# A change to a kernel

A Trainium2 kernel in raw Bass. Each change is traced through the code before it is run; then its result is given, and at the end why.

## The inputs

From the reference program:

~~~python
D_MODEL = 1024
BATCH = 1
SEQ = 128
DEPTH = 1
DEC_BATCH = 1
DEC_SEQ = 512
PAST_LEN = 128
GRID_W = 64
HG_HEADS = 4
HG_DK = 128
HG_DV = 128
HG_CHUNK = 64
DA_HEADS = 4
DA_DQK = 64
DA_DV = 2 * DA_DQK
Q_BLOCK = 128
N_EXPERTS = 16
EC_CAPACITY = 2
D_FF_EXPERT = 1024
ROPE_BASE = 10000.0
EPS = 1e-6
HG_W = HG_HEADS * HG_DK
HG_WV = HG_HEADS * HG_DV
DA_WQK = DA_HEADS * 2 * DA_DQK
DA_WV = DA_HEADS * DA_DV
SPLIT_SIZES = (HG_W, HG_W, HG_W, HG_WV, HG_WV, DA_WQK, DA_WQK, DA_WV, 2 * D_MODEL)
N_IN = sum(SPLIT_SIZES)
kernel_name = 'hybrid_hgrn2_diffattn_ec_moe_diffusion_step'
_drawn_inputs = setup_inputs
def setup_inputs(seed: int = 0) -> dict:
    key = jax.random.key(seed)
    ks = jax.random.split(key, 26)
    def nrm(k, shape, s):
        return jax.random.normal(k, shape, jnp.float32) * s
    D = D_MODEL
    return {
        'x_prompt': nrm(ks[0], (BATCH, SEQ, D), 1.0),
        'x_sample': nrm(ks[1], (DEC_BATCH, DEC_SEQ, D), 1.0),
        'cache_k': nrm(ks[2], (DEC_BATCH, DEPTH, PAST_LEN, DA_HEADS, 2, DA_DQK), 1.0),
        'cache_v': nrm(ks[3], (DEC_BATCH, DEPTH, PAST_LEN, DA_HEADS, DA_DV), 1.0),
        'state_hgrn': nrm(ks[4], (DEC_BATCH, DEPTH, 2, HG_HEADS, HG_DK, HG_DV), 0.5),
        'c': nrm(ks[5], (DEC_BATCH, D), 1.0),
        'c_ctx': nrm(ks[6], (D,), 1.0),
        'norm1_w': 1.0 + nrm(ks[7], (DEPTH, D), 0.02),
        'norm2_w': 1.0 + nrm(ks[8], (DEPTH, D), 0.02),
        'w_mod': nrm(ks[9], (DEPTH, D, 6 * D), 0.5 * D ** -0.5),
        'b_mod': nrm(ks[10], (DEPTH, 6 * D), 0.02),
        'w_in': nrm(ks[11], (DEPTH, D, N_IN), D ** -0.5),
        'b_gate': nrm(ks[12], (DEPTH, 2 * D), 0.02),
        'hgrn_lb_logits': nrm(ks[13], (2, DEPTH + 1, HG_W), 0.1),
        'hgrn_norm_w': 1.0 + nrm(ks[14], (DEPTH, HG_HEADS, HG_DV), 0.02),
        'qk_norm_w': 1.0 + nrm(ks[15], (DEPTH, 2, DA_DQK), 0.02),
        'diff_lambda': nrm(ks[16], (DEPTH, 4, DA_DQK), 0.1),
        'diff_subln_w': 1.0 + nrm(ks[17], (DEPTH, DA_DV), 0.02),
        'w_branch_hgrn': nrm(ks[18], (DEPTH, HG_WV, D), HG_WV ** -0.5),
        'w_branch_attn': nrm(ks[19], (DEPTH, DA_WV, D), DA_WV ** -0.5),
        'w_out': nrm(ks[20], (DEPTH, D, D), D ** -0.5),
        'router_w': nrm(ks[21], (DEPTH, D, N_EXPERTS), D ** -0.5),
        'w_exp_gate': nrm(ks[22], (DEPTH, N_EXPERTS, D, D_FF_EXPERT), D ** -0.5),
        'w_exp_up': nrm(ks[23], (DEPTH, N_EXPERTS, D, D_FF_EXPERT), D ** -0.5),
        'w_exp_down': nrm(ks[24], (DEPTH, N_EXPERTS, D_FF_EXPERT, D), D_FF_EXPERT ** -0.5),
    }
def setup_inputs(seed=0):
    import zlib
    import numpy as np
    out = dict(_drawn_inputs(seed))
    spreads = {}
    factors = {'cache_k': 3.467,
     'cache_v': 2.863,
     'state_hgrn': 8.0,
     'norm1_w': 3.01,
     'norm2_w': 8.0,
     'b_gate': 8.0,
     'hgrn_norm_w': 8.0,
     'qk_norm_w': 2.776,
     'diff_lambda': 7.664,
     'diff_subln_w': 25.076}
    for name, (base, spread) in spreads.items():
        noise = np.random.default_rng([zlib.crc32(name.encode()), seed]).standard_normal(out[name].shape)
        drawn = base * np.exp(spread * noise) if base else spread * noise
        out[name] = jnp.asarray(drawn.astype(out[name].dtype))
    for name, factor in factors.items():
        out[name] = (out[name] * factor).astype(out[name].dtype)
    return out
~~~

## The kernel

This version passes the check below. Parts that the changes do not touch are left out, as marked.

~~~python
from contextlib import ExitStack
import concourse.bass as bass
from concourse import mybir
F32 = mybir.dt.float32
F32R = mybir.dt.float32r
U32 = mybir.dt.uint32
I32 = mybir.dt.int32
ALU = mybir.AluOpType
ACT = mybir.ActivationFunctionType
AX_X = mybir.AxisListType.X
P = 128
D = 1024
KD = D // P
NCTX, NLAT, NPAST = 128, 512, 128
T = NCTX + NLAT
NT = T // P
H = 4
DQK = 64
NE = 16
CAP_LAT, CAP_CTX = 2 * NLAT // NE, 2 * NCTX // NE
CAP = CAP_LAT + CAP_CTX
EPS = 1e-6
SCALE = DQK ** -0.5
LAM_INIT = 0.2
LEVELS = 7
C_HQ, C_FF, C_FB, C_HI, C_HG, C_DQ, C_DK, C_DV, C_GL = (512 * i for i in range(9))
TOK = [C_DQ, C_DK, C_DV, C_HI, C_HG]
K_ID, K_MASK, K_RESET, K_SEL, K_COS, K_SIN = 0, 128, 128 + 14 * 64, 1664, 2048, 2304
K_N = K_SIN + 256
K_COLS = 245
def fused_step(nc, A, outs):
    y_prompt, y_sample, new_k, new_v, new_state = outs
    xn_rows = nc.dram_tensor("xn_rows", (T, D), F32, kind="Internal").ap()
    y_rows = nc.dram_tensor("y_rows", (T, D), F32, kind="Internal").ap()
    w_in, w_mod = A["w_in"][0], A["w_mod"][0]
    x_tile = [A["x_prompt"][0]] + [A["x_sample"][0, i * P:(i + 1) * P, :] for i in range(4)]
    with ExitStack() as ctx:
        def sem(name):
            return ctx.enter_context(nc.semaphore(name))
        N_ARENA = 30680
        arena = ctx.enter_context(nc.sbuf_tensor("arena", [P, N_ARENA], F32))[:, :]
        top = [0]
        def take(n):
            a = arena[:, top[0]:top[0] + n]
            top[0] += n
            assert top[0] <= N_ARENA, (top[0], N_ARENA)
            return a
        NRAW = 3
        raw = [take(2048) for _ in range(NRAW)]
        o_x = top[0]
        X = take(12544)
# ... lines 52 to 62 left out
        ident = const[:, K_ID:K_ID + 128]
# ... lines 64 to 69 left out
        def col(n):
            at[0] += n
            return cols[:, at[0] - n:at[0]]
# ... lines 73 to 103 left out
        def part(base, n):
            return X[:, base:base + n]
# ... lines 106 to 121 left out
        QB = part(11264, 1280).rearrange("p (d t) -> p d t", d=2)
# ... lines 123 to 127 left out
        E = [part(4480, 1280).rearrange("p (d t) -> p d t", d=2), part(5760, 1280).rearrange("p (d t) -> p d t", d=2)]
        KS = [part(b, 1280).rearrange("p (d t) -> p d t", d=2) for b in (7040, 11264)]
        QC = [part(b, 640).rearrange("p (d t) -> p d t", d=2) for b in (8320, 10624)]
        attn = part(8960, 640)
        SC = part(9600, 768).rearrange("p (d j e) -> p d j e", d=2, j=3)
        SO = part(10368, 256).rearrange("p (d e) -> p d e", d=2)
# ... lines 134 to 137 left out
        x1 = part(0, 5120).rearrange("p (i n) -> p i n", i=NT)
# ... lines 139 to 148 left out
        m0 = o_vso + 2560
        wctx = arena[:, m0:m0 + 128]
        vals = arena[:, m0 + 128:m0 + 208]
        idxf = arena[:, m0 + 208:m0 + 288]
        idxu = arena[:, m0 + 288:m0 + 368].bitcast(U32)
        gT = arena[:, m0 + 368:m0 + 384]
        iT = arena[:, m0 + 384:m0 + 400].bitcast(U32)
        gcur = arena[:, m0 + 400:m0 + 402]
        icur = arena[:, m0 + 402:m0 + 404].bitcast(U32)
        iscat = arena[:, m0 + 404:m0 + 405].bitcast(U32)
        A2f = arena[:, m0 + 512:m0 + 1152].rearrange("p (k t) -> p k t", k=KD)
        B2f = arena[:, m0 + 1152:m0 + 1792].rearrange("p (k t) -> p k t", k=KD)
        G2 = arena[:, m0 + 1792:m0 + 2816]
        xg = arena[:, m0 + 2816:m0 + 3840]
        aa = arena[:, m0 + 3840:m0 + 4864]
        assert 4864 <= 5120
        G2s = G2
        NRE = 6
        eraw = [part(0, 2048), part(2048, 2048), part(4096, 2048)] + raw
        ye = part(6144, 1024)
        xgt = part(7168, 640)
        xgt3 = xgt.rearrange("p (k t) -> p k t", k=KD)
        NHL = 3
        Wh = [ctx.enter_context(nc.sbuf_tensor(f"w_hi{s}", [P, 2048], F32R))[:, :] for s in range(NHL)]
        Wl = [ctx.enter_context(nc.sbuf_tensor(f"w_lo{s}", [P, 2048], F32R))[:, :] for s in range(NHL)]
        act_hi = ctx.enter_context(nc.sbuf_tensor("act_hi", [P, KD, T], F32R))[:, :, :]
        act_lo = ctx.enter_context(nc.sbuf_tensor("act_lo", [P, KD, T], F32R))[:, :, :]
        brow = arena[:, o_vso + 2048:o_vso + 2560]
        yq = [v_hg, arena[:, o_vso + 2560:o_vso + 5120].rearrange("p (i n) -> p i n", i=NT)]
        kctx = yq[1][:, 0, :]
        xh, xl = (w[:, 0, :].rearrange("p (k t) -> p k t", k=KD) for w in (act_hi, act_lo))
        ah, al = (w[:, 1, :].rearrange("p (k t) -> p k t", k=KD) for w in (act_hi, act_lo))
        PS = ctx.enter_context(nc.psum_tensor("ps", [P, 4096], F32))[:, :]
        def pair(n):
            return PS[:, 1024 * n:1024 * n + 1024]
        def bank(b):
            return PS[:, 512 * b:512 * b + 512]
        xpsum = pair(3).rearrange("p (k t) -> p k t", k=KD)[:, :, 0:CAP]
        def as2(a):
            return a.rearrange("p (b t) -> p b t", b=2)[:, :, 0:320]
        def halves(a):
            return a.rearrange("p (b t) -> p b t", b=2)
# ... lines 191 to 193 left out
        USE = {}
        def use(key, pr, units=2, beside=0):
            assert key not in USE
            USE[key] = (pr, ledger[pr] - beside, ledger[pr] + units, units)
            ledger[pr] += units
        PIECES, RAWNO, SPLITNO, RELEASE = [], {}, {}, {}
        def piece(key, srcs, split=True):
            RAWNO[key] = len(PIECES)
            if split:
                SPLITNO[key] = len(SPLITNO)
            PIECES.append((key, srcs, split))
        def rows(w, c0, n, k0, k):
            return w[k0 * P:(k0 + k) * P, c0:c0 + n].rearrange("(k p) n -> p k n", p=P)
        def mod_pieces(j):
            for s in range(2):
                piece(("mod", j, s), [(0, 512, 4, rows(w_mod, 512 * j, 512, 4 * s, 4))], split=False)
        ITER = [(h, i) for h in range(H) for i in range(NT)]
        NI = len(ITER)
        STEPS = []
# ... lines 213 to 227 left out
        def head_pieces(h):
            piece(("f", h), [(0, 128, 8, rows(w_in, C_FF + 128 * h, 128, 0, 8)), (1024, 128, 8, rows(w_in, C_FB + 128 * h, 128, 0, 8))])
            piece(("q", h), [(0, 128, 8, rows(w_in, C_HQ + 128 * h, 128, 0, 8))])
        def gl_piece(c):
            piece(("gl", c), [(0, 256, 8, rows(w_in, C_GL + 256 * c, 256, 0, 8))])
# ... lines 233 to 250 left out
        def projections(h):
            return [("pf", h, 0, 0), ("pf", h, 0, 1), ("pf", h, 1, 0), ("pf", h, 1, 1), ("pq", h, 0), ("pq", h, 1)]
# ... lines 253 to 277 left out
        LATE = [4, 5, 10, 11]
# ... lines 279 to 298 left out
        def modpair(j):
            return 3 if 6 <= j < 10 else 2
        for st in STEPS:
# ... lines 302 to 357 left out
            elif k == "top":
                use(("gi",), 3)
        def filled(eng, key):
            eng.wait_ge(full[USE[key][0]], USE[key][2])
        def release(ins, key):
            return ins.then_inc(free[USE[key][0]], USE[key][3])
        def begin(pe, key):
            if USE[key][1]:
                pe.wait_ge(free[USE[key][0]], USE[key][1])
        def wrote(ins, key):
            return ins.then_inc(full[USE[key][0]], USE[key][3])
        s_small = sem("s_small")
# ... lines 370 to 390 left out
            sem(n) for n in ("s_x1in", "s_x1", "s_sq2", "s_r2", "s_xn2", "s_h2", "s_rm", "s_re", "s_aff"))
        s_xrow = [sem("s_xrow0"), sem("s_xrow1")]
        s_gi, s_gt, s_kc = sem("s_gi"), sem("s_gt"), sem("s_kc")
        s_nk, s_nv, s_st, s_yrow, s_yout = (sem(n) for n in ("s_nk", "s_nv", "s_st", "s_yrow", "s_yout"))
        s_st0, s_go = sem("s_st0"), sem("s_go")
        s_brow, s_brow11, s_lbt, s_scan = sem("s_brow"), sem("s_brow11"), sem("s_lbt"), sem("s_scan")
        s_icq, s_xgm, s_rt, s_ebl2, s_tbl = (sem(n) for n in ("s_icq", "s_xgm", "s_rt", "s_ebl2", "s_tbl"))
        s_er = [sem(f"s_er{s}") for s in range(NRE)]
        s_eh, s_el, s_eu = sem("s_eh"), sem("s_el"), sem("s_eu")
        s_icp, s_gath, s_xgT, s_xgf, s_xgh, s_xgl = (sem(n) for n in ("s_icp", "s_gath", "s_xgT", "s_xgf", "s_xgh", "s_xgl"))
        s_gt_e, s_up, s_dn, s_silu, s_a, s_aT, s_afc, s_ahi, s_alo, s_y, s_scat, s_gcp = (sem(n) for n in (
            "s_gt_e", "s_up", "s_dn", "s_silu", "s_a", "s_aT", "s_afc", "s_ahi", "s_alo", "s_y", "s_scat", "s_gcp"))
# ... lines 403 to 435 left out
        def landed(eng, key):
            eng.wait_ge(s_raw[RAWNO[key] % NRAW], rawfill[key])
        def rawv(key):
            return raw[RAWNO[key] % NRAW]
        def hl(key):
            s = SPLITNO[key] % NHL
            return Wh[s], Wl[s]
        SPLITS = [k for k, _, sp in PIECES if sp]
        AHEAD = 2
        before = {}
# ... lines 446 to 469 left out
        def width(key):
            return 1024 if key[0] == "q" else 2048
        block = ctx.enter_context(nc.Block())
        @block.sync
        def _(sp):
# ... lines 475 to 483 left out
            def load(n):
                key, srcs, split = PIECES[n]
                if n >= NRAW:
                    old = PIECES[n - NRAW][0]
                    if old in SPLITNO:
                        sp.wait_ge(s_lo, SPLITNO[old] + 1)
                    else:
                        sp.wait_ge(*used[old])
                for off, cols, k, src in srcs:
                    dst = raw[n % NRAW][:, off:off + cols * k].rearrange("p (k n) -> p k n", k=k)
                    sp.dma_start(dst, src).then_inc(s_raw[n % NRAW], 16)
            def load_x(i):
                if i >= 2:
                    filled(sp, ("xT", i - 2))
                sp.dma_start(xt[i % 2], x_tile[i]).then_inc(s_x[i % 2], 16)
            def load_brow(j):
                sp.dma_start((brow11 if j == 11 else brow)[0:1, :], A["b_mod"][0:1, 512 * j:512 * j + 512]).then_inc(s_brow11 if j == 11 else s_brow, 16)
# ... lines 501 to 512 left out
            for n in range(8, len(PIECES) - 1):
                if n == out_at["nk"]:
                    sp.wait_ge(s_qr, 2 * NT)
                    sp.dma_start(new_k[0, 0].rearrange("t h m d -> t (h m d)"), kctx).then_inc(s_nk, 16)
                    for d in range(2):
                        sp.dma_start(state0[:, d], A["state_hgrn"][0, 0, d].rearrange("h k e -> k h e")).then_inc(s_st0, 16)
                if n == out_at["nv"]:
                    sp.wait_ge(free[USE[("tok", 2, 0)][0]], USE[("tok", 2, 0)][2])
                    sp.dma_start(new_v[0, 0].rearrange("t h d -> t (h d)"), vd[:, 0, :]).then_inc(s_nv, 16)
                if n in (RAWNO[("gl", 2)], RAWNO[("gl", 4)]):
                    filled(sp, ("o", H - 1) if n == RAWNO[("gl", 2)] else ("g1", 4, 1))
                    load_brow(4 if n == RAWNO[("gl", 2)] else 5)
                load(n)
                if n == RAWNO[("out", 0, 0)]:
                    sp.wait_ge(s_mg, 8)
                    for i in range(NT):
                        sp.dma_start(x1[:, i, :], x_tile[i]).then_inc(s_x1in, 16)
                    sp.dma_start(router, A["router_w"][0].rearrange("(k p) e -> p k e", p=P)).then_inc(s_x1in, 16)
            filled(sp, ("g1", 5, 1))
            load_brow(10)
            load_brow(11)
            for i in range(NT):
                sp.wait_ge(s_x1, NT + i + 1)
                sp.dma_start(y_rows[i * P:(i + 1) * P, :], x1[:, i, :]).then_inc(s_yrow, 16)
            for i in range(NT):
                sp.wait_ge(s_xn2, i + 1)
                sp.dma_start(xn_rows[i * P:(i + 1) * P, :], xn2[i % 2]).then_inc(s_xrow[i % 2], 16)
            load(len(PIECES) - 1)
            wg, wu, wd = (A[n][0] for n in ("w_exp_gate", "w_exp_up", "w_exp_down"))
            def epiece(w, e, k, slot):
                src = w[bass.ds(e, 1), bass.ts(k, 2 * P), :].rearrange("a (k p) n -> p (a k) n", p=P)
                sp.dma_start(eraw[slot].rearrange("p (k n) -> p k n", k=2), src).then_inc(s_er[slot], 16)
            sp.wait_ge(s_yrow, 16 * NT)
            sp.wait_ge(s_xn2, NT)
            sp.wait_ge(s_sq2, NT)
            for n in range(8):
# ... lines 549 to 551 left out
                if n >= NRE:
                    sp.wait_ge(s_el, n - NRE + 1)
                epiece(wg if n < 4 else wu, 0, n % 4, n % NRE)
            with sp.Fori(1, NE) as e:
                for j in range(12):
                    sp.wait_ge(s_el, e * 12 + (j - 4 - NRE + 1))
                    if j < 4:
                        epiece(wg, e, j, (j + 2) % NRE)
# ... lines 560 to 563 left out
            for j in range(4):
                sp.wait_ge(s_el, 188 + j - NRE + 1)
                epiece(wd, NE - 1, j, (188 + j) % NRE)
            sp.wait_ge(s_scat, 16 * NE)
            sp.dma_start(y_prompt[0], y_rows[0:NCTX, :]).then_inc(s_yout, 16)
            sp.dma_start(y_sample[0], y_rows[NCTX:T, :]).then_inc(s_yout, 16)
            sp.wait_ge(s_nk, 16)
            sp.wait_ge(s_nv, 16)
            sp.wait_ge(s_st, 16 * H)
            sp.wait_ge(s_yout, 32)
        @block.gpsimd
        def _(pool):
            g = nc.gpsimd
            chain = [0]
            def link(ins):
                chain[0] += 1
                ins.then_inc(s_pool, 1)
                pool.wait_ge(s_pool, chain[0])
            g.memset(negh, -0.5).then_inc(s_neg, 1)
            pool.wait_ge(s_neg, 1)
            def rroot(out, ss, n, sig, w):
                link(g.tensor_scalar(out, ss, 1.0 / n, EPS, ALU.mult, ALU.add))
                g.tensor_tensor(out, out, negh[:, 0:w], ALU.pow).then_inc(sig, 1)
            for i in range(NT):
                pool.wait_ge(s_sq1, i + 1)
                rroot(rs1[:, i:i + 1], ss1[:, i:i + 1], D, s_r1, 1)
            for n in range(2 * NT):
                pool.wait_ge(s_rdq, n + 1)
                rroot(rsq[:, n, :], ssq[:, n, :], DQK, s_rq, 8)
            for n in range(NI):
                pool.wait_ge(s_sqo, n + 1)
                if n:
                    pool.wait_ge(s_onb, n)
                rroot(rso, sso, P, s_ro, 1)
            for h in range(H):
                pool.wait_ge(s_so, 2 * (h + 1))
                pool.dma_start(new_state[0, 0, :, h].rearrange("d k e -> k d e"), SO).then_inc(s_st, 16)
                pool.wait_ge(s_rd5, h + 1)
                rroot(rs5, ss5, P, s_r5, 5)
            for i in range(NT):
                pool.wait_ge(s_sq2, i + 1)
                rroot(rs2[:, i:i + 1], ss2[:, i:i + 1], D, s_r2, 1)
            pool.wait_ge(s_gt, 2)
            for s in range(2):
                pool.wait_ge(s_xrow[s], 16 * (3 - s))
            pool.wait_ge(s_yrow, 16 * NT)
            def fetch():
                g.indirect_dma_start(out=xg[0:CAP, :], out_offset=None, in_=xn_rows,
                                     in_offset=bass.IndirectOffsetOnAxis(ap=icur[0:CAP, 0:1], axis=0)).then_inc(s_gath, 16)
            def gather(e):
                pool.wait_ge(s_xgT, e)
                g.tensor_copy(icur[0:CAP, 0:1], iT[0:CAP, bass.ds(e, 1)]).then_inc(s_icp, 1)
                pool.wait_ge(s_icp, e + 1)
                pool.sem_inc(s_go, 1)
                fetch()
            def scatter(e):
                g.tensor_copy(iscat[0:CAP, 0:1], iT[0:CAP, bass.ds(e, 1)]).then_inc(s_icq, 1)
                pool.wait_ge(s_icq, e + 1)
                pool.wait_ge(s_y, e + 1)
                pool.sem_inc(s_go, 1)
                g.indirect_dma_start(out=y_rows, out_offset=bass.IndirectOffsetOnAxis(ap=iscat[0:CAP, 0:1], axis=0),
                                     in_=ye[0:CAP, :], in_offset=None, compute_op=ALU.add).then_inc(s_scat, 16)
                pool.wait_ge(s_scat, 16 * e + 16)
            g.tensor_copy(icur[0:CAP, 0:1], iT[0:CAP, 0:1]).then_inc(s_icp, 1)
            pool.wait_ge(s_icp, 1)
            fetch()
            gather(1)
            gather(2)
            with pool.Fori(2, NE - 1) as e:
                gather(e + 1)
                scatter(e - 2)
            for e in range(NE - 3, NE):
                scatter(e)
        @block.scalar
        def _(act):
            a = nc.scalar
            act.wait_ge(s_small, 32)
            a.activation(cond, condf, ACT.Silu).then_inc(s_cond, 1)
            def square_x(t):
                act.wait_ge(s_x[t % 2], 16 * (t // 2 + 1))
                if t:
                    act.wait_ge(s_sq1, t)
                a.activation(sq1, xt[t % 2], ACT.Square, accum_out=ss1[:, t:t + 1]).then_inc(s_sq1, 1)
# ... lines 647 to 649 left out
            def hi(key):
                n, w = SPLITNO[key], width(key)
                landed(act, key)
                if n >= NHL:
                    act.wait_ge(*used[SPLITS[n - NHL]])
                a.activation(hl(key)[0][:, 0:w], rawv(key)[:, 0:w], ACT.Copy).then_inc(s_hi, 1)
            def evac(dst, key, func=ACT.Copy, src=None, **kw):
                filled(act, key)
                release(a.activation(dst, src, func, **kw), key)
            def da_exp(n):
                h, i = ITER[n]
                nk = 640 if i else 128
                act.wait_ge(s_nm, n + 1)
                for m in range(2):
                    filled(act, ("s", n, m))
                    release(a.activation(pm[n % 2][m][:, 0:nk], pair(m)[:, 0:nk], ACT.Exp, scale=SCALE,
                                         bias=nm[n % 2][:, m:m + 1], accum_out=zz[n % 2][:, m:m + 1]), ("s", n, m))
            for n, st in enumerate(STEPS):
# ... lines 668 to 772 left out
                elif k == "mrg":
                    if st[1] == 0:
                        filled(act, ("gl", 15))
                        filled(act, ("gl", 14))
                        for c in range(8):
                            a.activation(act_hi[:, c, :], (oh, oa)[c // 4][:, c % 4, :], ACT.Copy).then_inc(s_oth, 1)
                    if st[1] == 7:
                        filled(act, ("my", 7))
                        filled(act, ("my", 6))
                        act.wait_ge(s_mg, 8)
                        for c in range(8):
                            a.activation(act_hi[:, c, :], mg[:, c, :], ACT.Copy).then_inc(s_mgh, 1)
                elif k == "h2T":
                    if st[1] == 0:
                        for t in range(NT):
                            act.wait_ge(s_x1, NT + t + 1)
                            if t:
                                act.wait_ge(s_sq2, t)
                            a.activation(sq2, x1[:, t, :], ACT.Square, accum_out=ss2[:, t:t + 1]).then_inc(s_sq2, 1)
                    if st[1] == NT:
                        act.wait_ge(s_rm, 1)
                        a.activation(aff, aff, ACT.Exp).then_inc(s_re, 1)
                        evac(affT[0:NE, :], ("affT",), src=pair(1)[0:NE, 0:T])
            def xhi(e):
                act.wait_ge(s_xgf, e + 1)
                a.activation(xh, xgt3, ACT.Copy).then_inc(s_xgh, 1)
            def ahi(e):
                act.wait_ge(s_aT, e + 1)
                a.activation(ah, xpsum, ACT.Copy).then_inc(s_ahi, 1)
            def silu(e):
                act.wait_ge(s_eu, e * 12)
                act.wait_ge(s_aT, e)
                a.activation(aa[0:CAP, :], pair(0)[0:CAP, :], ACT.Silu).then_inc(s_silu, 1)
            def body(e, last=False):
                for j in range(12):
                    ehi_at(e, j)
                    if j == 3:
                        ahi(e - 1)
                    if j == 7:
                        silu(e)
                    if j == 10 and not last:
                        xhi(e + 1)
            def ehi_at(e, j):
                act.wait_ge(s_er[(j + 2) % NRE], (e * 2 + (j - 4) // 6 + 1) * 16)
                act.wait_ge(s_eu, e * 12 + (j - 6))
                a.activation(Wh[(j + 2) % NHL], eraw[(j + 2) % NRE], ACT.Copy).then_inc(s_eh, 1)
            xhi(0)
            for n in range(8):
                act.wait_ge(s_er[n % NRE], 16 * (n // NRE + 1))
                if n >= NHL:
                    act.wait_ge(s_eu, n - 2)
                a.activation(Wh[n % NHL], eraw[n % NRE], ACT.Copy).then_inc(s_eh, 1)
            act.wait_ge(s_eu, 4)
            a.activation(aa[0:CAP, :], pair(0)[0:CAP, :], ACT.Silu).then_inc(s_silu, 1)
            xhi(1)
            body(1)
            with act.Fori(2, NE - 1) as e:
                body(e)
            body(NE - 1, last=True)
            for n in range(188, 192):
                act.wait_ge(s_er[n % NRE], 16 * (n // NRE + 1))
                act.wait_ge(s_eu, n - 2)
                a.activation(Wh[n % NHL], eraw[n % NRE], ACT.Copy).then_inc(s_eh, 1)
                if n == 188:
                    ahi(NE - 1)
        @block.vector
        def _(dve):
            v = nc.vector
            chain = [0]
            def link(ins):
                chain[0] += 1
                ins.then_inc(s_v, 1)
                dve.wait_ge(s_v, chain[0])
            count = {}
            def own(sig):
                count[sig.name] = count.get(sig.name, 0) + 1
                dve.wait_ge(sig, count[sig.name])
            def read(key):
                dve.wait_ge(free[USE[key][0]], USE[key][2])
            def lo(key):
                n, w = SPLITNO[key], width(key)
                dve.wait_ge(s_hi, n + 1)
                h_, l_ = hl(key)
                v.tensor_tensor(l_[:, 0:w], rawv(key)[:, 0:w], h_[:, 0:w].bitcast(F32), ALU.subtract).then_inc(s_lo, 1)
            def norm_x(t):
                dve.wait_ge(s_r1, t + 1)
                v.tensor_scalar(xt[t % 2], xt[t % 2], rs1[:, t:t + 1], None, ALU.mult).then_inc(s_xn, 1)
                own(s_xn)
            def norm_x2(t):
                dve.wait_ge(s_r2, t + 1)
                if t >= 2:
                    dve.wait_ge(s_xrow[t % 2], 16 * (t // 2))
                v.tensor_scalar(xn2[t % 2], x1[:, t, :], rs2[:, t:t + 1], None, ALU.mult).then_inc(s_xn2, 1)
                own(s_xn2)
            def sum_q(g, i):
                dve.wait_ge(s_sqq, 5 * g + i + 1)
                v.tensor_reduce(ssq[:, 5 * g + i, :], sqq.rearrange("p (g e) -> p g e", g=8), AX_X, ALU.add).then_inc(s_rdq, 1)
                own(s_rdq)
# ... lines 871 to 895 left out
            def da_max(n):
                nk = 640 if ITER[n][1] else 128
                for m in range(2):
                    filled(dve, ("s", n, m))
                    link(v.tensor_reduce(mx[:, m:m + 1], pair(m)[:, 0:nk], AX_X, ALU.max))
                v.tensor_scalar(nm[n % 2], mx, -SCALE, None, ALU.mult).then_inc(s_nm, 1)
                own(s_nm)
            def da_comb(n):
                nk = 640 if ITER[n][1] else 128
                dve.wait_ge(free[1], USE[("s", n, 1)][2])
                dve.wait_ge(free[0], USE[("s", n, 0)][2])
                z, r = zz[n % 2], rz[n % 3]
                link(v.reciprocal(r, z))
                link(v.scalar_tensor_tensor(out=mix, in0=r[:, 1:2], scalar=z[:, 0:1], in1=lam[:, 0:1], op0=ALU.mult, op1=ALU.mult))
                p0, p1 = (q[:, 0:nk] for q in pm[n % 2])
                v.scalar_tensor_tensor(out=p0, in0=p1, scalar=mix, in1=p0, op0=ALU.mult, op1=ALU.add).then_inc(s_A, 1)
                own(s_A)
            def da_norm(n):
                dve.wait_ge(s_ro, n + 1)
                if n:
                    dve.wait_ge(s_oaT, n)
                v.tensor_scalar(onb, bank(6)[:, 0:P], rso, rz[n % 3][:, 0:1], ALU.mult, ALU.mult).then_inc(s_onb, 1)
                own(s_onb)
            def blocks(a, lv):
                return a.rearrange("p (g b) -> p g b", b=128 >> lv)
            def part_of(a, lv, second):
                half = 64 >> lv
                b = blocks(a, lv)
                return b[:, :, half:2 * half] if second else b[:, :, 0:half]
            def sub(h, lv):
                half = 64 >> lv
                e = E[lv % 2]
                shape = [P, NT * 64 // half, half]
                f, b = blocks(bb[:, 0, :], lv), blocks(bb[:, 1, :], lv)
                rf = f[:, :, half - 1:half].broadcast_to(shape)
                rb = b[:, :, half:half + 1].broadcast_to(shape)
                link(v.tensor_tensor(part_of(e[:, 0, :], lv, 1), f[:, :, half:2 * half], rf, ALU.subtract))
                link(v.tensor_tensor(part_of(e[:, 0, :], lv, 0), rf, f[:, :, 0:half], ALU.subtract))
                link(v.tensor_tensor(part_of(e[:, 1, :], lv, 0), b[:, :, 0:half], rb, ALU.subtract))
                v.tensor_tensor(part_of(e[:, 1, :], lv, 1), rb, b[:, :, half:2 * half], ALU.subtract).then_inc(s_sub, 1)
                own(s_sub)
            def place(h, lv):
                nb, half = 1 << lv, 64 >> lv
                for d in range(2):
                    filled(dve, ("lev", h, lv, d))
                    out = attn.rearrange("p (c g b) -> p c g b", c=NT, g=nb)
                    out = out[:, :, :, half:2 * half] if d == 0 else out[:, :, :, 0:half]
                    msk = masks[:, d, lv, :].rearrange("p (c g j) -> p c g j", c=1, g=nb).broadcast_to([P, NT, nb, half])
                    src = bank(4 + 2 * (lv % 2) + d)[:, 0:320].rearrange("p (c g j) -> p c g j", c=NT, g=nb)
                    release(v.copy_predicated(out, msk.bitcast(I32), src), ("lev", h, lv, d))
                    read(("lev", h, lv, d))
# ... lines 947 to 958 left out
            for n, st in enumerate(STEPS):
# ... lines 960 to 1090 left out
                elif k == "states":
# ... lines 1092 to 1094 left out
                    for d in range(2):
                        filled(dve, ("U", h, d))
                        U = bank(4 + d).rearrange("p (s e) -> p s e", s=4)
# ... lines 1098 to 1163 left out
                elif k == "h2T":
# ... lines 1165 to 1169 left out
                    if i < NT:
# ... lines 1171 to 1178 left out
                        read(("h2T", i))
                        v.tensor_tensor(h2_, h2_, modc[:, 24:32, c:c + 1].broadcast_to([P, KD, P]), ALU.add).then_inc(s_h2, 1)
                        own(s_h2)
                        if i + 2 < NT:
                            norm_x2(i + 2)
                    else:
                        logits = bank(0)[:, 0:NT * NE].rearrange("p (i e) -> p i e", i=NT)
                        filled(dve, ("rt",))
                        link(v.tensor_reduce(rmx, logits, AX_X, ALU.max))
                        v.tensor_tensor(aff, logits, rmx.unsqueeze(2).broadcast_to([P, NT, NE]), ALU.subtract).then_inc(s_rm, 1)
                        own(s_rm)
                        dve.wait_ge(s_re, 1)
# ... lines 1191 to 1194 left out
                elif k == "top":
# ... lines 1196 to 1205 left out
                    link(v.tensor_copy(idxf[0:NE, 0:CAP], idxu[0:NE, 0:CAP]))
                    v.tensor_scalar(idxf[0:NE, 0:CAP_LAT], idxf[0:NE, 0:CAP_LAT], float(NCTX), None, ALU.add).then_inc(s_gi, 1)
                    own(s_gi)
                    filled(dve, ("gi",))
                    v.tensor_copy(gT[0:CAP, :], pair(3)[0:CAP, 0:NE]).then_inc(s_gt, 1)
                    own(s_gt)
                    v.tensor_copy(iT[0:CAP, :], pair(3)[0:CAP, NE:2 * NE]).then_inc(s_gt, 1)
                    own(s_gt)
                    for dst, src in ((A2f, A2), (B2f, modc[:, 24:32, :])):
                        link(v.tensor_copy(dst[:, :, 0:CAP_LAT], src[:, :, 1:2].broadcast_to([P, KD, CAP_LAT])))
                        link(v.tensor_copy(dst[:, :, CAP_LAT:CAP], src[:, :, 0:1].broadcast_to([P, KD, CAP_CTX])))
            def elo(sl, ready, slot):
                dve.wait_ge(s_eh, ready)
                v.tensor_tensor(Wl[sl], eraw[slot], Wh[sl].bitcast(F32), ALU.subtract).then_inc(s_el, 1)
            def xmod(e):
                dve.wait_ge(s_xgT, e + 1)
                v.tensor_tensor(xgt3, xpsum, A2f, ALU.mult).then_inc(s_xgm, 1)
                dve.wait_ge(s_xgm, e + 1)
                v.tensor_tensor(xgt3, xgt3, B2f, ALU.add).then_inc(s_xgf, 1)
                dve.wait_ge(s_xgf, e + 1)
            def xlo(e):
                dve.wait_ge(s_xgh, e + 1)
                v.tensor_tensor(xl, xgt3, xh.bitcast(F32), ALU.subtract).then_inc(s_xgl, 1)
            def hidden(e, up_made):
                dve.wait_ge(s_silu, e + 1)
                dve.wait_ge(s_eu, up_made)
                v.tensor_tensor(aa[0:CAP, :], aa[0:CAP, :], pair(1)[0:CAP, :], ALU.mult).then_inc(s_a, 1)
            def alo(e):
                dve.wait_ge(s_ahi, e + 1)
                v.tensor_tensor(al, xpsum, ah.bitcast(F32), ALU.subtract).then_inc(s_alo, 1)
            def yout(e, first=False):
                dve.wait_ge(s_eu, min(e * 12 + 20, 12 * NE) if isinstance(e, int) else e * 12 + 20)
                if not first:
                    dve.wait_ge(s_scat, 16 * e)
                v.scalar_tensor_tensor(out=ye[0:CAP, :], in0=pair(2)[0:CAP, :], scalar=gT[0:CAP, bass.ds(e, 1)], in1=G2[0:CAP, :],
                                       op0=ALU.mult, op1=ALU.mult).then_inc(s_y, 1)
            def body(e, first=False, second=False, last=False):
                for j in range(12):
                    elo((j + 2) % NHL, e * 12 + (j - 3), (j + 2) % NRE)
                    if j == 3:
                        alo(e - 1)
                    if j == 4 and not first:
                        yout(e - 2, first=second)
                    if j == 9 and not last:
                        xmod(e + 1)
                    if j == 10:
                        if not last:
                            xlo(e + 1)
                        hidden(e, e * 12 + 4)
            dve.wait_ge(s_gt, 1)
            xmod(0)
            xlo(0)
            for n in range(8):
                elo(n % NHL, n + 1, n % NRE)
            xmod(1)
            xlo(1)
            hidden(0, 8)
            body(1, first=True)
            body(2, second=True)
# ... lines 1265 to 1275 left out
        def _(pe):
            t = nc.tensor
            def mm3(out, s, m, start, stop):
                (sh, sl), (mh, ml) = s, m
                t.matmul(out, sh, mh, start=start, stop=False)
                t.matmul(out, sh, ml, start=False, stop=False)
                return t.matmul(out, sl, mh, start=False, stop=stop)
            def both(key, k):
                a, b = hl(key)
                return [w[:, 0:width(key)].rearrange("p (k n) -> p k n", k=k) for w in (a, b)]
            def rows_group(kind, g, s):
                key = (kind, g, s)
                pe.wait_ge(s_lo, SPLITNO[key] + 1)
# ... lines 1289 to 1302 left out
            def columns(pr, wh, wl, a0, nk):
                for b in range(2):
                    ins = column_half(pr, b, wh, wl, a0, nk)
                return ins
            def column_half(pr, b, wh, wl, a0, nk):
                tok = slice(320 * b, 320 * b + 320)
                for kk in range(nk):
                    ins = mm3(bank(2 * pr + b)[:, 0:320], (wh[:, kk, :], wl[:, kk, :]),
                              (act_hi[:, a0 + kk, tok], act_lo[:, a0 + kk, tok]), kk == 0, kk == nk - 1)
                return ins
            def scores(n):
                h, i = ITER[n]
                for m in range(2):
                    r = slice(64 * m, 64 * m + 64)
                    begin(pe, ("s", n, m))
                    q = qT[r, h, P * i:P * i + P]
                    if i == 0:
                        ins = t.matmul(pair(m)[:, 0:P], q, kT[r, h, 0:P], start=True, stop=True)
                    else:
                        t.matmul(pair(m)[:, 0:512], q, kT[r, h, P:T], start=True, stop=True)
                        ins = t.matmul(pair(m)[:, 512:640], q, ckT[r, h, :], start=True, stop=True)
                    wrote(ins, ("s", n, m))
            pe.wait_ge(s_small, 32)
            for n, st in enumerate(STEPS):
# ... lines 1327 to 1457 left out
                elif k == "o":
# ... lines 1459 to 1463 left out
                    for c in range(NT):
                        tok = slice(P * c, P * c + P)
                        ins = t.matmul(pair(3)[:, tok], attn[:, tok], v_hg[:, c, hs], start=True, stop=c == 0)
                        if c:
                            for d in range(2):
                                j = c - 1 if d == 0 else 4 - c
                                S = state0[:, d, h, :] if j == 0 else SC[:, d, j - 1, :]
# ... lines 1471 to 1521 left out
                elif k == "top":
                    pe.wait_ge(s_gi, 1)
                    begin(pe, ("gi",))
                    t.transpose(pair(3)[0:CAP, 0:NE], vals[0:NE, 0:CAP], ident[0:NE, 0:NE])
                    wrote(t.transpose(pair(3)[0:CAP, NE:2 * NE], idxf[0:NE, 0:CAP], ident[0:NE, 0:NE]), ("gi",))
            def turn_x(e, first=False):
                pe.wait_ge(s_gath, (e + 1) * 16)
                for q in range(KD):
                    ins = t.transpose(pair(3)[:, P * q:P * q + CAP], xg[0:CAP, P * q:P * q + P], ident[0:CAP, 0:CAP])
                ins.then_inc(s_xgT, 1)
            def piece_mm(pr, ready, sl, hi_, lo_, j):
                pe.wait_ge(s_el, ready)
                wh, wl = (w[sl].rearrange("p (k n) -> p k n", k=2) for w in (Wh, Wl))
                for kk in range(2):
                    kt = 2 * j + kk
                    for b in range(2):
                        cs = slice(512 * b, 512 * b + 512)
                        ins = mm3(bank(2 * pr + b)[0:CAP, :], (hi_[:, kt, :], lo_[:, kt, :]), (wh[:, kk, cs], wl[:, kk, cs]), kt == 0, kt == 7)
                ins.then_inc(s_eu, 1)
            def turn_a(e):
                pe.wait_ge(s_a, e + 1)
                for q in range(KD):
                    ins = t.transpose(pair(3)[:, P * q:P * q + CAP], aa[0:CAP, P * q:P * q + P], ident[0:CAP, 0:CAP])
                ins.then_inc(s_aT, 1)
            def body(e, first=False, last=False):
                for j in range(12):
                    m, q = j // 4, j % 4
                    if j == 0:
                        pe.wait_ge(s_silu, e)
                    if j == 4:
                        pe.wait_ge(s_a, e)
                    if j == 6 and not last:
                        pe.wait_ge(s_alo, e)
                        turn_x(e + 1)
                    if j == 8:
                        pe.wait_ge(s_alo, e)
                        if not first:
                            pe.wait_ge(s_y, e - 1)
                    hi_, lo_ = (xh, xl) if m < 2 else (ah, al)
                    if j == 0:
                        pe.wait_ge(s_xgl, e + 1)
                    piece_mm(m, e * 12 + (j - 3), (j + 2) % NHL, hi_, lo_, q)
                if not last:
                    pe.wait_ge(s_xgm, e + 2)
                turn_a(e)
            turn_x(0)
            pe.wait_ge(s_xgl, 1)
            for n in range(8):
                piece_mm(n // 4, n + 1, n % NHL, xh, xl, n % 4)
            pe.wait_ge(s_xgm, 1)
            turn_x(1)
            pe.wait_ge(s_xgm, 2)
            turn_a(0)
            body(1, first=True)
# ... lines 1576 to 1582 left out
_INS = ['x_prompt', 'x_sample', 'cache_v', 'state_hgrn', 'w_mod', 'b_mod', 'w_in', 'diff_lambda', 'w_branch_hgrn', 'w_branch_attn', 'w_out', 'router_w', 'w_exp_gate', 'w_exp_up', 'w_exp_down']
_OUTS = [((1, 128, 1024), 'float32'), ((1, 512, 1024), 'float32'), ((1, 1, 128, 4, 2, 64), 'float32'),
# ... lines 1585 to 1613 left out
def columns_of(x):
    import numpy as np
    def by_p(a, k):
        return np.moveaxis(a.reshape(-1, k, P), 2, 0)
    parts = [by_p(x["norm1_w"], 8), by_p(x["norm2_w"], 8),
             np.stack([by_p(x["c_ctx"], 8)[:, 0], by_p(x["c"], 8)[:, 0]], 2),
             by_p(x["b_mod"], 48), by_p(x["b_gate"], 16), x["hgrn_norm_w"][0].T, x["diff_subln_w"].T,
             by_p(x["hgrn_lb_logits"], 4), np.broadcast_to(x["qk_norm_w"].reshape(1, 128), (P, 128))]
    return np.ascontiguousarray(np.concatenate([a.reshape(P, -1) for a in parts], 1))
def kernel(**inputs):
# ... lines 1624 to 1629 left out
    for name in _INS:
        a = _np.ascontiguousarray(inputs[name])
        arrays[f"in_{name}_dram"] = a
        A[name] = nc.dram_tensor(f"in_{name}_dram", a.shape, _mybir.dt.from_np(a.dtype), kind="ExternalInput").ap()
# ... lines 1634 to 1636 left out
    for name, a in laid.items():
        arrays[name + "_dram"] = a
        A[name] = nc.dram_tensor(name + "_dram", a.shape, F32, kind="ExternalInput").ap()
    outs = []
    for i, (shape, dtype) in enumerate(_OUTS):
        dt = _mybir.dt.from_np(_np.dtype(dtype))
        outs.append(nc.dram_tensor(f"out_{i}_dram", shape, dt, kind="ExternalOutput").ap())
# ... lines 1644 to 1647 left out
~~~

## The check

Each version is built for the chip and then run in the instruction-level simulator with its race detector on. The run must end, and the outputs must be finite and agree with the reference within bounds. A version can fail by a data race, a semaphore race, a deadlock, NaN or inf, wrong values, a read of memory that it has not written, or a refusal by the build. The simulator fills memory that was never written with NaN and refuses most reads of bytes that still belong to an earlier tile. The race detector takes semaphore waits and drains, with what follows from them, as order. Queue order serves between TensorE's matmuls and transposes, except in the row-tile case below; on another engine it does not order a compute instruction's write after an earlier compute instruction's read, whatever the distance. It also counts as data races, when nothing orders them, two engines on one PSUM bank and 32-partition quadrant, reads included; two matmuls from different row tiles of one tiling mode into one bank and quadrant; and two Pool instructions in which different Q7 cores both read or both write the same 16 partitions, the cores being counted from each operand's start partition. A wait on an engine's compute instruction covers its earlier compute instructions. Most reads of SBUF or PSUM bytes last written under another tensor's name are refused, padding included.

## Change 1, to the kernel above

~~~diff
--- before.py
+++ after.py
@@ -31,9 +31,9 @@
 def fused_step(nc, A, outs):
     y_prompt, y_sample, new_k, new_v, new_state = outs
     xn_rows = nc.dram_tensor("xn_rows", (T, D), F32, kind="Internal").ap()
-    y_rows = nc.dram_tensor("y_rows", (T, D), F32, kind="Internal").ap()
     w_in, w_mod = A["w_in"][0], A["w_mod"][0]
     x_tile = [A["x_prompt"][0]] + [A["x_sample"][0, i * P:(i + 1) * P, :] for i in range(4)]
+    y_tile = [y_prompt[0]] + [y_sample[0, i * P:(i + 1) * P, :] for i in range(4)]
     with ExitStack() as ctx:
         def sem(name):
             return ctx.enter_context(nc.semaphore(name))
@@ -156,6 +156,9 @@
         gcur = arena[:, m0 + 400:m0 + 402]
         icur = arena[:, m0 + 402:m0 + 404].bitcast(U32)
         iscat = arena[:, m0 + 404:m0 + 405].bitcast(U32)
+        iscatc = arena[:, m0 + 405:m0 + 406].bitcast(U32)
+        iS = arena[:, m0 + 408:m0 + 424].bitcast(U32)
+        iC = arena[:, m0 + 424:m0 + 440].bitcast(U32)
         A2f = arena[:, m0 + 512:m0 + 1152].rearrange("p (k t) -> p k t", k=KD)
         B2f = arena[:, m0 + 1152:m0 + 1792].rearrange("p (k t) -> p k t", k=KD)
         G2 = arena[:, m0 + 1792:m0 + 2816]
@@ -177,6 +180,7 @@
         yq = [v_hg, arena[:, o_vso + 2560:o_vso + 5120].rearrange("p (i n) -> p i n", i=NT)]
         kctx = yq[1][:, 0, :]
         xh, xl = (w[:, 0, :].rearrange("p (k t) -> p k t", k=KD) for w in (act_hi, act_lo))
+        xh1, xl1 = (w[:, 2, :].rearrange("p (k t) -> p k t", k=KD) for w in (act_hi, act_lo))
         ah, al = (w[:, 1, :].rearrange("p (k t) -> p k t", k=KD) for w in (act_hi, act_lo))
         PS = ctx.enter_context(nc.psum_tensor("ps", [P, 4096], F32))[:, :]
         def pair(n):
@@ -391,7 +395,7 @@
             sem(n) for n in ("s_x1in", "s_x1", "s_sq2", "s_r2", "s_xn2", "s_h2", "s_rm", "s_re", "s_aff"))
         s_xrow = [sem("s_xrow0"), sem("s_xrow1")]
         s_gi, s_gt, s_kc = sem("s_gi"), sem("s_gt"), sem("s_kc")
-        s_nk, s_nv, s_st, s_yrow, s_yout = (sem(n) for n in ("s_nk", "s_nv", "s_st", "s_yrow", "s_yout"))
+        s_nk, s_nv, s_st, s_yrow = (sem(n) for n in ("s_nk", "s_nv", "s_st", "s_yrow"))
         s_st0, s_go = sem("s_st0"), sem("s_go")
         s_brow, s_brow11, s_lbt, s_scan = sem("s_brow"), sem("s_brow11"), sem("s_lbt"), sem("s_scan")
         s_icq, s_xgm, s_rt, s_ebl2, s_tbl = (sem(n) for n in ("s_icq", "s_xgm", "s_rt", "s_ebl2", "s_tbl"))
@@ -533,7 +537,7 @@
             load_brow(11)
             for i in range(NT):
                 sp.wait_ge(s_x1, NT + i + 1)
-                sp.dma_start(y_rows[i * P:(i + 1) * P, :], x1[:, i, :]).then_inc(s_yrow, 16)
+                sp.dma_start(y_tile[i], x1[:, i, :]).then_inc(s_yrow, 16)
             for i in range(NT):
                 sp.wait_ge(s_xn2, i + 1)
                 sp.dma_start(xn_rows[i * P:(i + 1) * P, :], xn2[i % 2]).then_inc(s_xrow[i % 2], 16)
@@ -564,13 +568,10 @@
             for j in range(4):
                 sp.wait_ge(s_el, 188 + j - NRE + 1)
                 epiece(wd, NE - 1, j, (188 + j) % NRE)
-            sp.wait_ge(s_scat, 16 * NE)
-            sp.dma_start(y_prompt[0], y_rows[0:NCTX, :]).then_inc(s_yout, 16)
-            sp.dma_start(y_sample[0], y_rows[NCTX:T, :]).then_inc(s_yout, 16)
+            sp.wait_ge(s_scat, 32 * NE)
             sp.wait_ge(s_nk, 16)
             sp.wait_ge(s_nv, 16)
             sp.wait_ge(s_st, 16 * H)
-            sp.wait_ge(s_yout, 32)
         @block.gpsimd
         def _(pool):
             g = nc.gpsimd
@@ -617,18 +618,22 @@
                 pool.sem_inc(s_go, 1)
                 fetch()
             def scatter(e):
-                g.tensor_copy(iscat[0:CAP, 0:1], iT[0:CAP, bass.ds(e, 1)]).then_inc(s_icq, 1)
-                pool.wait_ge(s_icq, e + 1)
+                g.tensor_copy(iscat[0:CAP_LAT, 0:1], iS[0:CAP_LAT, bass.ds(e, 1)]).then_inc(s_icq, 1)
+                g.tensor_copy(iscatc[0:CAP_CTX, 0:1], iC[0:CAP_CTX, bass.ds(e, 1)]).then_inc(s_icq, 1)
+                pool.wait_ge(s_icq, 2 * e + 2)
                 pool.wait_ge(s_y, e + 1)
                 pool.sem_inc(s_go, 1)
-                g.indirect_dma_start(out=y_rows, out_offset=bass.IndirectOffsetOnAxis(ap=iscat[0:CAP, 0:1], axis=0),
-                                     in_=ye[0:CAP, :], in_offset=None, compute_op=ALU.add).then_inc(s_scat, 16)
-                pool.wait_ge(s_scat, 16 * e + 16)
+                g.indirect_dma_start(out=y_sample[0], out_offset=bass.IndirectOffsetOnAxis(ap=iscat[0:CAP_LAT, 0:1], axis=0),
+                                     in_=ye[0:CAP_LAT, :], in_offset=None, compute_op=ALU.add).then_inc(s_scat, 16)
+                g.indirect_dma_start(out=y_prompt[0], out_offset=bass.IndirectOffsetOnAxis(ap=iscatc[0:CAP_CTX, 0:1], axis=0),
+                                     in_=ye[CAP_LAT:CAP, :], in_offset=None, compute_op=ALU.add).then_inc(s_scat, 16)
+                pool.wait_ge(s_scat, 32 * e + 32)
             g.tensor_copy(icur[0:CAP, 0:1], iT[0:CAP, 0:1]).then_inc(s_icp, 1)
             pool.wait_ge(s_icp, 1)
             fetch()
             gather(1)
             gather(2)
+            pool.wait_ge(s_gt, 4)
             with pool.Fori(2, NE - 1) as e:
                 gather(e + 1)
                 scatter(e - 2)
@@ -793,9 +798,9 @@
                         act.wait_ge(s_rm, 1)
                         a.activation(aff, aff, ACT.Exp).then_inc(s_re, 1)
                         evac(affT[0:NE, :], ("affT",), src=pair(1)[0:NE, 0:T])
-            def xhi(e):
+            def xhi(e, to=xh):
                 act.wait_ge(s_xgf, e + 1)
-                a.activation(xh, xgt3, ACT.Copy).then_inc(s_xgh, 1)
+                a.activation(to, xgt3, ACT.Copy).then_inc(s_xgh, 1)
             def ahi(e):
                 act.wait_ge(s_aT, e + 1)
                 a.activation(ah, xpsum, ACT.Copy).then_inc(s_ahi, 1)
@@ -816,15 +821,21 @@
                 act.wait_ge(s_er[(j + 2) % NRE], (e * 2 + (j - 4) // 6 + 1) * 16)
                 act.wait_ge(s_eu, e * 12 + (j - 6))
                 a.activation(Wh[(j + 2) % NHL], eraw[(j + 2) % NRE], ACT.Copy).then_inc(s_eh, 1)
-            xhi(0)
-            for n in range(8):
+            def ehi_first(n):
                 act.wait_ge(s_er[n % NRE], 16 * (n // NRE + 1))
                 if n >= NHL:
                     act.wait_ge(s_eu, n - 2)
                 a.activation(Wh[n % NHL], eraw[n % NRE], ACT.Copy).then_inc(s_eh, 1)
-            act.wait_ge(s_eu, 4)
-            a.activation(aa[0:CAP, :], pair(0)[0:CAP, :], ACT.Silu).then_inc(s_silu, 1)
-            xhi(1)
+            filled(act, ("out", 1, NT - 1))
+            for n in range(NHL):
+                ehi_first(n)
+            xhi(0)
+            for n in range(NHL, 8):
+                ehi_first(n)
+                if n == 6:
+                    act.wait_ge(s_eu, 4)
+                    a.activation(aa[0:CAP, :], pair(0)[0:CAP, :], ACT.Silu).then_inc(s_silu, 1)
+            xhi(1, xh1)
             body(1)
             with act.Fori(2, NE - 1) as e:
                 body(e)
@@ -1211,6 +1222,10 @@
                     own(s_gt)
                     v.tensor_copy(iT[0:CAP, :], pair(3)[0:CAP, NE:2 * NE]).then_inc(s_gt, 1)
                     own(s_gt)
+                    v.tensor_copy(iC[0:CAP_CTX, :], pair(3)[0:CAP_CTX, 2 * NE:3 * NE]).then_inc(s_gt, 1)
+                    own(s_gt)
+                    v.tensor_scalar(iS[0:CAP_LAT, :], pair(3)[0:CAP_LAT, NE:2 * NE], -float(NCTX), None, ALU.add).then_inc(s_gt, 1)
+                    own(s_gt)
                     for dst, src in ((A2f, A2), (B2f, modc[:, 24:32, :])):
                         link(v.tensor_copy(dst[:, :, 0:CAP_LAT], src[:, :, 1:2].broadcast_to([P, KD, CAP_LAT])))
                         link(v.tensor_copy(dst[:, :, CAP_LAT:CAP], src[:, :, 0:1].broadcast_to([P, KD, CAP_CTX])))
@@ -1223,9 +1238,9 @@
                 dve.wait_ge(s_xgm, e + 1)
                 v.tensor_tensor(xgt3, xgt3, B2f, ALU.add).then_inc(s_xgf, 1)
                 dve.wait_ge(s_xgf, e + 1)
-            def xlo(e):
+            def xlo(e, to=(xh, xl)):
                 dve.wait_ge(s_xgh, e + 1)
-                v.tensor_tensor(xl, xgt3, xh.bitcast(F32), ALU.subtract).then_inc(s_xgl, 1)
+                v.tensor_tensor(to[1], xgt3, to[0].bitcast(F32), ALU.subtract).then_inc(s_xgl, 1)
             def hidden(e, up_made):
                 dve.wait_ge(s_silu, e + 1)
                 dve.wait_ge(s_eu, up_made)
@@ -1236,7 +1251,7 @@
             def yout(e, first=False):
                 dve.wait_ge(s_eu, min(e * 12 + 20, 12 * NE) if isinstance(e, int) else e * 12 + 20)
                 if not first:
-                    dve.wait_ge(s_scat, 16 * e)
+                    dve.wait_ge(s_scat, 32 * e)
                 v.scalar_tensor_tensor(out=ye[0:CAP, :], in0=pair(2)[0:CAP, :], scalar=gT[0:CAP, bass.ds(e, 1)], in1=G2[0:CAP, :],
                                        op0=ALU.mult, op1=ALU.mult).then_inc(s_y, 1)
             def body(e, first=False, second=False, last=False):
@@ -1252,13 +1267,15 @@
                         if not last:
                             xlo(e + 1)
                         hidden(e, e * 12 + 4)
-            dve.wait_ge(s_gt, 1)
+            for n in range(NHL):
+                elo(n % NHL, n + 1, n % NRE)
             xmod(0)
             xlo(0)
-            for n in range(8):
+            for n in range(NHL, 8):
                 elo(n % NHL, n + 1, n % NRE)
-            xmod(1)
-            xlo(1)
+                if n == 6:
+                    xmod(1)
+            xlo(1, (xh1, xl1))
             hidden(0, 8)
             body(1, first=True)
             body(2, second=True)
@@ -1523,7 +1540,8 @@
                     pe.wait_ge(s_gi, 1)
                     begin(pe, ("gi",))
                     t.transpose(pair(3)[0:CAP, 0:NE], vals[0:NE, 0:CAP], ident[0:NE, 0:NE])
-                    wrote(t.transpose(pair(3)[0:CAP, NE:2 * NE], idxf[0:NE, 0:CAP], ident[0:NE, 0:NE]), ("gi",))
+                    t.transpose(pair(3)[0:CAP, NE:2 * NE], idxf[0:NE, 0:CAP], ident[0:NE, 0:NE])
+                    wrote(t.transpose(pair(3)[0:CAP_CTX, 2 * NE:3 * NE], idxf[0:NE, CAP_LAT:CAP], ident[0:NE, 0:NE]), ("gi",))
             def turn_x(e, first=False):
                 pe.wait_ge(s_gath, (e + 1) * 16)
                 for q in range(KD):
@@ -1557,19 +1575,21 @@
                         pe.wait_ge(s_alo, e)
                         if not first:
                             pe.wait_ge(s_y, e - 1)
-                    hi_, lo_ = (xh, xl) if m < 2 else (ah, al)
+                    hi_, lo_ = (ah, al) if m == 2 else (xh1, xl1) if first else (xh, xl)
                     if j == 0:
                         pe.wait_ge(s_xgl, e + 1)
                     piece_mm(m, e * 12 + (j - 3), (j + 2) % NHL, hi_, lo_, q)
                 if not last:
                     pe.wait_ge(s_xgm, e + 2)
                 turn_a(e)
+            pe.wait_ge(s_gt, 4)
             turn_x(0)
             pe.wait_ge(s_xgl, 1)
             for n in range(8):
                 piece_mm(n // 4, n + 1, n % NHL, xh, xl, n % 4)
-            pe.wait_ge(s_xgm, 1)
-            turn_x(1)
+                if n == 4:
+                    pe.wait_ge(s_xgm, 1)
+                    turn_x(1)
             pe.wait_ge(s_xgm, 2)
             turn_a(0)
             body(1, first=True)
~~~

### Trace

1. The hunks in order.
 - `y_rows` goes and `y_tile` slices the two outputs.
 - New arena words: `iscatc` (m0+405), `iS` (m0+408..424), `iC` (m0+424..440).
 - New `xh1, xl1` = chunk 2 of `act_hi`/`act_lo`.
 - `s_yout` goes.
 - SP stores x1 into `y_tile`, and its final wait on `s_scat` becomes 32*NE.
 - Pool `scatter` makes two index copies and two accumulating DMAs, and a wait `s_gt` 4 precedes its loop.
 - ACT: `xhi(e, to)`; `ehi_first` 0..2 run ahead of `xhi(0)` behind `filled(act, ("out", 1, NT - 1))`; Silu moves after n == 6; `xhi(1, xh1)`.
 - DVE: two more `s_gt` copies; `xlo(e, to)`; `yout` waits 32*e; three `elo` precede `xmod(0)`, and `xmod(1)` follows n == 6.
 - PE: a third transpose into pair(3) columns 32..48; body(1) uses `xh1`; a wait on `s_gt` 4; `turn_x(1)` after piece 4.

2. Are the outputs ordered between plain stores and accumulates? SP stores five tiles with `s_yrow` reaching 80, and Pool has `pool.wait_ge(s_yrow, 16 * NT)` before its first gather, hence before any scatter. Nothing reads the outputs later, so the removed `s_yout` wait guarded only the removed copies. SP's final wait on `s_scat` is for 512 = 16 experts × 2 × 16.

3. Index values. `idxf` latent columns hold index + 128; `iS` = pair(3) − 128, giving 0..511 for `y_sample[0]` (512 rows). Context columns 64..80 never had 128 added. The third transpose takes `idxf[0:NE, CAP_LAT:CAP]`, [16, 16], with a 16×16 identity, to [16, 16] at columns 32..48 of bank 6. `iC` therefore holds 0..127 for `y_prompt[0]`. `ye[64:80]` holds the context rows, in the same order as `iscatc[0:16]`. Each tensor receives unique rows within a DMA, since a single expert's top-k picks are distinct.

4. Are `iS` and `iC` written before use? Each is filled for all 16 columns, rows 0..63 and 0..15, and `scatter` reads just those rows. `pool.wait_ge(s_gt, 4)` stands before the Fori, so scatter(0) follows both. The words 405..440 lie between `iscat` at 404 and `A2f` at 512, overlapping no other name in that table. An older tenant of those bytes, `kctx`, also covers `vals` and `gT`, which DVE writes earlier in the same step; the waits for that are in omitted lines.

5. Does PE overwrite pair(3) under the new DVE reads? `turn_x(0)` writes banks 6 and 7. Pool's first fetch needs only `s_gt` 2, so `s_gath` 16 alone would not cover the last two copies; the added `pe.wait_ge(s_gt, 4)` does. `own(s_gt)` brings DVE to 4 without needing PE. DVE reads PSUM, which is legal, and writes uint32 into SBUF.

6. Scatter counts. e = 0: copies raise `s_icq` to 2, wait 2; DMAs raise `s_scat` to 32, wait 32. e = 7: waits 16 and 256. e = 15: 32 and 512. Both DMAs share one semaphore, which the Trainium skill's DMA page warns about when a partial count is awaited; here each wait asks for the whole total of all DMAs issued, so it cannot pass early. The next copies into `iscat` and `iscatc` follow that wait. Both copies start at partition 0, so core 0 owns 0..15 in each. `yout(e)` waits 32*e, meaning experts 0..e−1 are scattered before `ye` is overwritten; `yout(0)` skips it, as before.

7. Early `Wh` writes. `ehi_first(0..2)` no longer sit behind `xhi(0)`. Could PE still be reading `Wh` for the output projection? `filled(act, ("out", 1, NT - 1))` waits for that group's last tile, and ACT's own h2T step already waited `s_x1` up to 2*NT = 10. The order inside that projection is partly left out (rows_group). DVE's `lo` reads preceded PE's through `s_lo`. For `Wl`, `elo(0..2)` wait `s_eh` 1..3, hence the same point.

8. Refills of eraw. Slot 0 is reloaded for n = 6 after `s_el` 1; that `elo` waited for ACT's `s_eh` 1, so both readers are done, and ACT's wait on 16 came before the increment to 32. Nothing there depends on `xlo(0)`.

9. Run the start for deadlock. ACT 0..2 need only loads; DVE elo 0..2 follow. PE turn_x(0) after gather 0 → `s_xgT` 1 → xmod(0) → xhi(0) → xlo(0), `s_xgl` 1. Pieces 0, 1, 2 raise `s_eu` to 3; ACT n = 3, 4, 5 wait 1, 2, 3. Piece 3 gives 4, so ACT n = 6 and Silu proceed. Piece 4 needs `s_el` 5, reached before xmod(1). PE then waits `s_xgm` 1 (met) and `s_gath` 32; gather(1) needs `s_xgT` 1 (met). `s_xgT` 2 frees xmod(1) after elo 6. ACT n = 7 waits `s_eu` 5 (met), elo 7 follows, pieces 5..7 finish. xhi(1) has `s_xgf` 2, xlo(1) has `s_xgh` 2, and hidden(0, 8) sees `s_eu` 8. turn_a(0) gets `s_xgm` 2 and `s_a` 1. No cycle appears.

10. xmod(1) rewrites `xgt` earlier than before. ACT's read in xhi(0) is covered by xlo(0)'s `s_xgh` 1. What covers DVE's own read in xlo(0), since DVE queue order does not serve? xmod(1) waits `s_xgT` 2; PE raised it after `pe.wait_ge(s_xgl, 1)`, which is xlo(0)'s completion. The chain holds.

11. PSUM overlap. Silu reads banks 0 and 1 once `s_eu` is 4, while PE goes on in banks 2, 3, 6, 7; PE returns to pair(0) in body(1) only after `s_silu` 1. xmod(1) reads 6 and 7 while pieces 5..7 write 2 and 3; turn_a(0) waits `s_xgm` 2.

12. The second operand pair. xhi(1) writes chunk 2 while pieces 5..7 may still read chunk 0: disjoint, 8 × 80 = 640 words filling T. Chunk 2's older readers, the projection matmuls, precede `s_xgT`. body(1) waits `s_xgl` 2 and reads `xh1, xl1` for m < 2, down uses `ah, al`. xhi(2) returns to `xh` at j = 10, after `ehi_at(1, 10)` waits `s_eu` 16; expert 0 finished at 8. body(2) reads `xh` for expert 2, and xhi(3) comes after `s_eu` 28, when all its gate and up pieces are done. Only body(1) has `first=True`, so the Fori trips agree.

13. Legality left over: accumulation stays on the Pool queue, as the Trainium skill's DMA page requires, and both output views start at offset 0. Whether the builder objects to data at partition 64 with offsets at partition 0 is unprinted; a DMA takes each side from its own pattern.

14. Nothing found stays open. The riskiest new access is xmod(1) overwriting `xgt` and reading xpsum amid expert 0's matmuls; `pe.wait_ge(s_xgl, 1)` ahead of `turn_x(1)` closes the first and `s_xgT` the second. The `("out", 1, NT - 1)` key and the split scatter are the residual risk. The forecast is that the version passes.

Verdict before the run: it passes the check (chance of passing: 86 in 100).

### Result

The version passed the check.

## Why change 1 passed

A near version failed with a data race:

~~~text
PsumBankConflict: PSUM bank conflict (core 0): PE WRITE(ps) and the earlier DVE READ(ps) both use PSUM bank 6, partitions 0-31, and nothing orders them: the earlier instruction is DVE instruction #765 and engine PE is only synchronized with DVE instructions through #763.
Prior Instruction I-3599 : DVE TensorScalarPtr wait:S[s_gt]>=3 out=[dt.uint32@arena_set+21656:[[30680, 64], [1, 16]]] in=[dt.float32@ps_set+3088:[[4096, 64], [1, 16]], -128] op0=AluOpType.add reverse0=False op1=AluOpType.bypass reverse1=False apply_transpose=False is_tensor_scalar_addr=False is_scalar_tensor_tensor=False is_tensor_tensor_scan=False negate_second_output=False  update:S[s_gt]++1
[cut]
~~~

From that version to this one:

~~~diff
--- before.py
+++ after.py
@@ -1583,4 +1583,5 @@
                     pe.wait_ge(s_xgm, e + 2)
                 turn_a(e)
+            pe.wait_ge(s_gt, 4)
             turn_x(0)
             pe.wait_ge(s_xgl, 1)
~~~

The easiest place to break is PSUM bank 6. The change adds two DVE reads of pair(3), into `iC` and `iS`, after the copy into `iT`. PE's next write there is `turn_x(0)`.

Its own wait is `s_gath` 16, and Pool's first `fetch()` asks only for `pool.wait_ge(s_gt, 2)`. That chain covers the `gT` and `iT` copies, not the two new ones. The added `pe.wait_ge(s_gt, 4)` covers both.

The near version lacks only that line. The message names DVE instruction #765, a read at ps 3088 (pair(3) starts at 3072, plus `NE` = 16), output uint32, op0 add with -128, waiting for `s_gt` 3: the `iS` copy. PE is synchronized only through #763, which is likely the `iT` copy. The PE writer is not identified beyond "PE WRITE(ps)"; `turn_x(0)` is likely.

The rule comes from the check text and the message: two engines on one bank and quadrant need an order. The Trainium skill's PSUM page calls such a collision a hardware error with wrong reads.

In the kernel before the change `s_gt` ended at 2, so the gather's chain reached every pair(3) read in "top", and no wait on PE was needed.

DVE's `own(s_gt)` waits need nothing further from PE, so the added wait closes no cycle.

The trace in hindsight. The forecast was right. Step 5 decided it: "`s_gath` 16 alone would not cover the last two copies; the added `pe.wait_ge(s_gt, 4)` does", which is what the near version's run shows. Step 14 ranks `xmod(1)` as the riskiest access instead; the chain step 10 gives for it holds.

The recounted numbers hold: `s_icq` 32 and `s_scat` 512 at e = 15, `s_eu` 16 and 28 before `xhi(2)` and `xhi(3)`, 8 × 80 = 640.

Step 4 leaned on left-out lines for `kctx`, step 7 on those for `("out", 1, NT - 1)`, and step 13 left the builder's view of partition-64 data unprinted. The pass settles all three for the build and the simulator; a chip run is not run.

To carry over. When a change adds a DVE read of a PSUM bank after the last signalled copy, check that the next TensorE write to that bank waits for the new count, and not only for a chain that starts from the older one.
